# A change to a kernel

A Trainium2 kernel in raw Bass. Each change is traced through the code before it is run; then its result is given, and at the end why.

## The inputs

From the reference program:

~~~python
D_MODEL = 1024
BATCH = 1
SEQ = 1024
DEPTH = 2
PLE_DIM = 256
RET_HEADS = 6
RET_HEAD_DIM = 64
RET_WIDTH = RET_HEADS * RET_HEAD_DIM
POOL_WINDOWS = (2, 4, 8, 16)
POOL_GROUPS = len(POOL_WINDOWS)
POOL_GROUP_DIM = 64
POOL_WIDTH = POOL_GROUPS * POOL_GROUP_DIM
MLSTM_HEADS = 4
MLSTM_HEAD_DIM = 96
MLSTM_WIDTH = MLSTM_HEADS * MLSTM_HEAD_DIM
MLSTM_CONV = 4
MIX_WIDTH = RET_WIDTH + POOL_WIDTH + MLSTM_WIDTH
IN_WIDTH = 4 * RET_WIDTH + POOL_WIDTH + 4 * MLSTM_WIDTH + 2 * MLSTM_HEADS
CHUNK = 128
D_FF = -(-8 * D_MODEL // (3 * 256)) * 256
ROPE_BASE = 10000.0
EPS = 1e-6
kernel_name = "hybrid_retention_pool_mlstm_block"
_drawn_inputs = setup_inputs
def setup_inputs(seed: int = 0) -> dict:
    key = jax.random.key(seed)
    ks = jax.random.split(key, 24)
    f32 = jnp.float32
    def nrm(k, shape, scale):
        return jax.random.normal(k, shape, f32) * scale
    def gain(k, shape):
        return 1.0 + 0.05 * jax.random.normal(k, shape, f32)
    return {
        "x": nrm(ks[0], (BATCH, SEQ, D_MODEL), 1.0),
        "p": nrm(ks[1], (DEPTH, BATCH, SEQ, PLE_DIM), 1.0),
        "positions": jnp.broadcast_to(jnp.arange(SEQ, dtype=jnp.int32), (BATCH, SEQ)),
        "norm_mix": gain(ks[2], (DEPTH, D_MODEL)),
        "w_in": nrm(ks[3], (DEPTH, D_MODEL, IN_WIDTH), D_MODEL ** -0.5),
        "ret_gn": gain(ks[4], (DEPTH, RET_WIDTH)),
        "pool_w": nrm(ks[5], (DEPTH, POOL_GROUPS, POOL_GROUP_DIM, POOL_GROUP_DIM), POOL_GROUP_DIM ** -0.5),
        "pool_scale": gain(ks[6], (DEPTH, POOL_WIDTH)),
        "conv_w": nrm(ks[7], (DEPTH, MLSTM_CONV, 2 * MLSTM_WIDTH), MLSTM_CONV ** -0.5),
        "conv_b": nrm(ks[8], (DEPTH, 2 * MLSTM_WIDTH), 0.02),
        "b_igate": nrm(ks[9], (DEPTH, MLSTM_HEADS), 0.1),
        "b_fgate": jnp.broadcast_to(jnp.linspace(3.0, 6.0, MLSTM_HEADS, dtype=f32), (DEPTH, MLSTM_HEADS)) + nrm(ks[10], (DEPTH, MLSTM_HEADS), 0.1),
        "mlstm_gn": gain(ks[11], (DEPTH, MLSTM_WIDTH)),
        "w_out": nrm(ks[12], (DEPTH, MIX_WIDTH, D_MODEL), MIX_WIDTH ** -0.5),
        "norm_ffn": gain(ks[13], (DEPTH, D_MODEL)),
        "w_gate_up": nrm(ks[14], (DEPTH, D_MODEL, 2 * D_FF), D_MODEL ** -0.5),
        "w_down": nrm(ks[15], (DEPTH, D_FF, D_MODEL), D_FF ** -0.5),
        "norm_ple": gain(ks[16], (DEPTH, D_MODEL)),
        "w_ple_gate": nrm(ks[17], (DEPTH, D_MODEL, D_MODEL), D_MODEL ** -0.5),
        "w_ple_proj": nrm(ks[18], (DEPTH, PLE_DIM, D_MODEL), PLE_DIM ** -0.5),
        "norm_final": gain(ks[19], (D_MODEL,)),
    }
def setup_inputs(seed=0):
    import zlib
    import numpy as np
    out = dict(_drawn_inputs(seed))
    spreads = {}
    factors = {'conv_b': 4.099,
     'b_igate': 200.0,
     'mlstm_gn': 2.725,
     'norm_ple': 5.67,
     'ret_gn': 3.118,
     'pool_scale': 2.94}
    for name, (base, spread) in spreads.items():
        noise = np.random.default_rng([zlib.crc32(name.encode()), seed]).standard_normal(out[name].shape)
        drawn = base * np.exp(spread * noise) if base else spread * noise
        out[name] = __import__('jax').numpy.asarray(drawn.astype(out[name].dtype))
    for name, factor in factors.items():
        out[name] = (out[name] * factor).astype(out[name].dtype)
    return out
~~~

## The kernel

This version passes the check below. Parts that the changes do not touch are left out, as marked.

~~~python
from contextlib import ExitStack
import numpy as np
import concourse.bass as bass
from concourse import mybir
F32 = mybir.dt.float32
F32R = mybir.dt.float32r
I32 = mybir.dt.int32
ACT = mybir.ActivationFunctionType
ALU = mybir.AluOpType
AX = mybir.AxisListType
P = 128
D = 1024
S = 1024
HALF = 512
# ... lines 15 to 18 left out
RW = RH * RD
PAIRS = RW // P
PW = 256
MH, MD = 4, 96
MW = MH * MD
MC = MW // P
CONV = 4
CHUNK = 128
NCH = S // CHUNK
# ... lines 28 to 33 left out
NBS = FT - NSTD
PARTS = [range(0, 8), range(8, 14), range(14, 22)]
U_GATES, U_MQ, U_MK, U_MV, U_MO, U_RG, U_POOL, U_RET, U_OUT, U_FFN = 0, 1, 4, 7, 10, 13, 16, 18, 27, 35
U_DN = U_FFN + 2 * NSTD
U_PROJ = U_DN + 8 * len(PARTS)
U_GATE = U_PROJ + 2
UNITS = U_GATE + 8
RING = 3
# ... lines 42 to 60 stand in the diff
A_CB = A_CW + 6 * CONV
A_GB = A_CB + 6
A_RG = A_GB + 1
A_PS = A_RG + PAIRS
A_MG = A_PS + 2
A_PW = A_MG + MC
# ... lines 67 to 97 left out
    return P * len(PARTS[part_of(u)[0]]) if U_DN <= u < U_PROJ else 1024
FILL0 = [sum(unit_fills(v) for v in range(u)) for u in range(UNITS + 1)]
# ... lines 100 to 108 stand in the diff
    "turn": lambda p: [(("kz", p, 0), 0), (("kz", p, 1), 1), (("vt", p, 0), 2), (("vt", p, 1), 3)],
    "scores": lambda p: [(("rs", p, e, h), 2 * e + h) for h in range(2) for e in range(2)],
# ... lines 111 to 117 left out
def plan_aux():
    table, order, per_bank = {}, 0, [0] * 4
    for item in MACRO:
# ... lines 121 to 126 left out
        for name, bank in fills:
            table[name] = (bank, order, per_bank[bank])
            order += 1
# ... lines 130 to 136 stand in the diff
def plan_weights():
    loads, occupant, took, raw_before = [], [None] * 6, {}, {}
    at, unit_turn, block_turn, last_in = 0, 0, 0, [None] * 4
# ... lines 140 to 146 left out
    for L in range(DEPTH):
# ... lines 148 to 165 left out
ROW_OF = {key: t for t, (key, _) in enumerate(LOADS)}
def ring_slot(L, u):
    return TOOK[("unit", L, u)][0]
class Signal:
    def __init__(self, sem, per_layer, start=0):
        self.sem, self.per_layer, self.start = sem, per_layer, start
    def at(self, layer, k):
# ... lines 173 to 178 stand in the diff
        def sb(name, shape, dt=F32):
            return ctx.enter_context(nc.sbuf_tensor(name, shape, dt))[:]
        def sem(name):
            return ctx.enter_context(nc.semaphore(name))
        XB = 4 * KC * S
# ... lines 184 to 186 left out
        hh_at, hl_at, x_at, mix_at, w_at = [arena_at + i * XB for i in range(5)]
# ... lines 188 to 190 left out
        const = sb("const", [P, C_ALL])
# ... lines 192 to 197 left out
        rows = sb("rows", [P, 2, S])
        small = sb("small", [P, 64])
        zero1 = sb("zero1", [P, 1])
        def at(name, offset, shape, dt=F32):
            return nc.alloc_sbuf_tensor_at(name, shape, dt, offset=offset)[:]
        hh = at("h_hi", hh_at, [P, KC, S], F32R)
        hl = at("h_lo", hl_at, [P, KC, S], F32R)
        hl_whole = at("h_whole", hl_at, [P, KC, S])
        x = at("x", x_at, [P, KC, S])
# ... lines 207 to 228 stand in the diff
        rw = [at(f"ret_t{i}", w_at + gw * i, [P, S]) for i in range(7)]
        keep_w = at("ffn_bw", w_at, [P, 2, 4, HALF], F32R)
        keep_b_whole = at("ffn_b_whole", mix_at, [P, 4, 4, HALF])
        keep_w_whole = at("ffn_bw_whole", w_at, [P, 2, 4, HALF])
        plo_whole = at("p_whole", w_at + 8192, [P, 2, S])
        sqr = at("squares", w_at + 16384, [P, 2, HALF])
        sg = at("silu_g", w_at + 16384, [P, 2, HALF])
        acc = at("square_sum", w_at + 20480, [P, 2, HALF])
        act_t = at("act", w_at + 20480, [P, 2, 2, HALF])
        diag = at("diag", w_at + 24576, [P, 2, 4, P])
        s_one = at("w_sum", w_at + 28672, [P, HALF])
        phi = at("p_hi", w_at, [P, 2, S], F32R)
# ... lines 241 to 248 stand in the diff
        ones = const[:, C_ONE:C_ONE + P]
        eps_c, one_c = small[:, 0:1], small[:, 1:2]
        mprev = small[0:MH, 8:8 + NCH]
        rt_c, rc_c = small[:, 16:24], small[:, 24:32]
        den_c, mean_c = small[:, 32:36], small[:, 40:44]
        stat = sb("stat", [P, NCH, MH])
# ... lines 255 to 267 left out
        aux_done = Signal(sem("aux_done"), AUX_FILLS)
        aux_emptied = [Signal(sem(f"aux_emptied{b}"), AUX_PER_BANK[b], 1) for b in range(4)]
# ... lines 270 to 288 left out
        act_hi_made = Signal(sem("act_hi_made"), FT)
        act_ready = Signal(sem("act_ready"), FT)
# ... lines 291 to 297 stand in the diff
        rc_sig = Signal(sem("token_rstd"), 6)
        ml_rt = Signal(sem("ml_root"), 1)
        ret_rstd = Signal(sem("ret_rstd"), 2 * PAIRS)
        ret_sq = Signal(sem("ret_squares"), 2 * PAIRS)
# ... lines 302 to 307 left out
        vec_step = Signal(sem("vec_step"), VEC_STEPS)
# ... lines 309 to 326 left out
        def aux_at(L, name):
            return aux_done.at(L, AUX[name][1] + 1)
        def aux_read(name):
            return aux_emptied[AUX[name][0]].sem
        def aux_read_at(L, name):
            return aux_emptied[AUX[name][0]].at(L, AUX[name][2] + 1)
        def aux_free_at(L, name):
            return aux_emptied[AUX[name][0]].at(L, AUX[name][2])
        def mark_at(L, name):
            return vec_step.at(L, marks[name])
        def pbank(u, k):
            return proj[:, (FILL0[u] + k) % 4, :]
        def abank(name):
            return aux[:, AUX[name][0], :]
# ... lines 341 to 373 left out
        def banks_of(b):
            group = proj if (NBS - 1 - b) % 2 else aux
            first = (FILL0[U_DN] - 4) % 4 if group is proj else 0
# ... lines 377 to 382 stand in the diff
            return a11, a12, a11, s_one, a21, a12, a22
        def operand_slot(L, b, i):
            at6 = TOOK[("block", L, b, i)][0]
            o = slice(HALF * (at6 % 2), HALF * (at6 % 2) + HALF)
# ... lines 387 to 392 left out
        def _(v):
            steps = [0]
            def count(mark=None):
                steps[0] += 1
                if mark is not None:
                    marks[mark] = steps[0]
            def step_at(L, mark=None):
                count(mark)
                return vec_step.at(L, steps[0])
            def norm_rows(L, i, halves_of=(0, 1)):
                for h in halves_of:
                    v.wait_ge(aux_read(("sum", i, h)), aux_read_at(L, ("sum", i, h)))
# ... lines 405 to 458 left out
            def angles(turn):
# ... lines 460 to 469 left out
                to, quarter_turn = ((1, 0.0), (2, 0.25))[turn]
# ... lines 471 to 477 left out
            def evacuate(L, u, k):
                v.wait_ge(filled(u, k), filled_at(L, u, k))
                src, scale, sl = pbank(u, k), rstd[:, k, :], hs(k)
                if u == U_GATES:
                    src, scale, dst = src[0:64], scale[0:64], mix[0:64, 0, sl]
                elif u < U_MV:
                    dst = convraw[:, (u - U_MQ) % 2, CONV - 1 + HALF * k:CONV - 1 + HALF * k + HALF]
                elif u < U_MO:
                    j = u - U_MV
                    dst = vm[:, 4 * k:4 * k + 4, P * j:P * j + P]
                    src = src.rearrange("p (n c) -> p n c", c=P)
                    scale = scale.rearrange("p (n c) -> p n c", c=P)
                elif u < U_RG:
                    dst = mix[:, 5 + u - U_MO, sl]
                elif u < U_POOL:
                    dst = mix[:, u - U_RG, sl]
                elif u < U_RET:
                    dst = mix[:, 3 + u - U_POOL, sl]
                else:
                    p, w = divmod(u - U_RET, 3)
                    dst = rqkv[:, p % 2, w, sl]
                v.tensor_tensor(dst, src, scale, ALU.mult).then_inc(emptied[bank(u, k)].sem, 1)
            def conv(L, c):
                u = U_MQ + c
                if c == 0 and L > 0:
# ... lines 503 to 509 stand in the diff
                for t in (2, 1, 0):
                    v.scalar_tensor_tensor(dst, r[:, t:t + S], w[t], dst, ALU.mult, ALU.add).then_inc(vec_step.sem, 1)
                    v.wait_ge(vec_step.sem, step_at(L, ("conv", c) if t == 0 else None))
            def running(L, src, bufs, op):
                for i in range(7):
                    sh, dst = 1 << i, bufs[i % 2]
                    a = src.rearrange("p (n c) -> p n c", c=CHUNK)
                    o = dst.rearrange("p (n c) -> p n c", c=CHUNK)
# ... lines 518 to 526 left out
            def gate_rows_1(L):
                v.wait_ge(emptied[bank(U_GATES, 0)].sem, emptied_at(L, U_GATES, 0))
                v.wait_ge(emptied[bank(U_GATES, 1)].sem, emptied_at(L, U_GATES, 1))
                v.tensor_scalar(m_[1][R4], m_[0][32:32 + MH], par[32:32 + MH, A_GB:A_GB + 1], None, ALU.add).then_inc(vec_step.sem, 1)
# ... lines 531 to 538 left out
            def gate_rows_3(L):
                u, bc = rows[R4, 0, :], m_[3][R4]
                v.scalar_tensor_tensor(u, m_[0][R4], par[R4, A_GB:A_GB + 1], bc, ALU.add, ALU.subtract).then_inc(vec_step.sem, 1)
                v.wait_ge(vec_step.sem, step_at(L))
                running(L, u, [m_[4][R4], m_[2][R4]], ALU.max)
            def gate_rows_4(L):
                u, bc, cm = rows[R4, 0, :], m_[3][R4], m_[4][R4]
                bc3, cm3 = bc.rearrange(by_chunk, c=CHUNK), cm.rearrange(by_chunk, c=CHUNK)
                for n in range(NCH - 1):
                    v.scalar_tensor_tensor(mprev[:, n + 1:n + 2], mprev[:, n:n + 1], cm3[:, n, CHUNK - 1:],
                                           bc3[:, n, CHUNK - 1:], ALU.max, ALU.add).then_inc(vec_step.sem, 1)
                    v.wait_ge(vec_step.sem, step_at(L))
                mp = mprev.unsqueeze(2).to_broadcast([MH, NCH, CHUNK])
                big = m_[2][R4].rearrange(by_chunk, c=CHUNK)
# ... lines 553 to 559 stand in the diff
                v.wait_ge(vec_step.sem, step_at(L, "m_row"))
                v.tensor_tensor(m_[3][R4].rearrange(by_chunk, c=CHUNK), u.rearrange(by_chunk, c=CHUNK),
                                big[:, :, CHUNK - 1:].to_broadcast([MH, NCH, CHUNK]), ALU.subtract).then_inc(vec_step.sem, 1)
                v.wait_ge(vec_step.sem, step_at(L, "pw_log"))
            def gate_rows_5(L):
                v.wait_ge(row_act.sem, row_act.at(L, 3))
                v.tensor_scalar(rows[64:64 + MH, 0, :], m_[0][R4], MSCALE, None, ALU.mult).then_inc(vec_step.sem, 1)
                v.wait_ge(vec_step.sem, step_at(L))
# ... lines 568 to 620 stand in the diff
                                       dmat.rearrange("p h c -> p (h c)"), ALU.mult,
                                       ALU.mult).then_inc(aux_emptied[3].sem, 1)
            def ml_b(L, n):
                E = MD + 1
                v.wait_ge(aux_done.sem, aux_at(L, ("int", n)))
                v.tensor_tensor(tnum[:, :, :], abank(("int", n))[:, 0:MH * E].rearrange("p (h e) -> p h e", h=MH),
                                tt[:, n, 2, :].unsqueeze(2).to_broadcast([P, MH, E]),
                                ALU.mult).then_inc(aux_emptied[1].sem, 1)
                v.wait_ge(aux_read(("int", n)), aux_read_at(L, ("int", n)))
# ... lines 630 to 646 stand in the diff
                v.wait_ge(vec_step.sem, step_at(L))
                v.tensor_tensor(den_c, den_c, tt[:, n, 3, :], ALU.max).then_inc(vec_step.sem, 1)
# ... lines 649 to 652 left out
                v.tensor_tensor(hx, num[:, :, 0:MD], den_c.unsqueeze(2).to_broadcast([P, MH, MD]),
                                ALU.mult).then_inc(vec_step.sem, 1)
                v.wait_ge(vec_step.sem, step_at(L))
                v.tensor_reduce(mean_c, hx, AX.X, ALU.add).then_inc(vec_step.sem, 1)
                v.wait_ge(vec_step.sem, step_at(L))
                v.tensor_scalar(mean_c, mean_c, -1.0 / MD, None, ALU.mult).then_inc(vec_step.sem, 1)
                v.wait_ge(vec_step.sem, step_at(L))
                v.tensor_tensor(hx, hx, mean_c.unsqueeze(2).to_broadcast([P, MH, MD]), ALU.add).then_inc(vec_step.sem, 1)
                v.wait_ge(vec_step.sem, step_at(L))
                v.tensor_tensor(tnum[:, :, 0:MD], hx, hx, ALU.mult).then_inc(vec_step.sem, 1)
                v.wait_ge(vec_step.sem, step_at(L))
                v.tensor_reduce(stat[:, n, :], tnum[:, :, 0:MD], AX.X, ALU.add).then_inc(vec_step.sem, 1)
# ... lines 665 to 738 left out
            def turn(L, p):
                for h in range(2):
# ... lines 741 to 743 left out
                    dst = KZ[:, hs(h)].rearrange("p (n e d) -> p n e d", n=4, e=2)
# ... lines 745 to 752 left out
            def scores(L, p):
# ... lines 754 to 757 left out
                for h in range(2):
                    for e in range(2):
                        dst = SC0.rearrange("p (n c) -> p n c", c=P) if e == 0 else sc1[:, :, :]
# ... lines 761 to 1044 left out
        def _(a):
# ... lines 1046 to 1086 left out
            def load_pair(L, q, i):
                f = PARTS[q][2 * i]
                to = pair_place(i + 4 if q == 1 else i)[2]
# ... lines 1090 to 1102 left out
            def ffn_blocks(L):
                for b in range(NBS):
                    x_bank, z_bank, y_bank = banks_of(b)
                    last = b == NBS - 1
# ... lines 1107 to 1169 left out
            for c in range(KC):
                a.wait_ge(x_landed[c], 16)
                a.activation(hh[:, c, :], x[:, c, :], ACT.Copy, scale=mix_gain[:, c:c + 1]).then_inc(first_hi, 1)
# ... lines 1173 to 1175 left out
            for L in range(DEPTH):
# ... lines 1177 to 1181 left out
                for item in MACRO:
                    what, args = item[0], item[1:]
                    if what == "norm":
# ... lines 1185 to 1191 left out
                        if L == 0:
                            a.wait_ge(unit_done.sem, unit_done.at(L, 2))
                            for h in range(2):
                                a.dma_start(posi[64 * h:64 * h + 64, :],
# ... lines 1196 to 1201 stand in the diff
                            a.wait_ge(row_act.sem, row_act.at(L, 1))
# ... lines 1203 to 1208 stand in the diff
                            a.activation(rows[96:96 + MH, 0, :], mix[0:MH, 4, :], ACT.Exp,
                                         scale=-1.0).then_inc(row_act.sem, 1)
# ... lines 1211 to 1219 stand in the diff
                                    r = slice(64 * h, 64 * h + 64)
                                    a.activation(table[r, hs(h)], ang[r, 1 + i, :], ACT.Sin).then_inc(pre_act, 1)
                            for i, table in enumerate((sinT, cosT) if L == 0 else ()):
# ... lines 1223 to 1226 left out
                    elif what == "ml_cols":
                        for b in range(4):
                            a.wait_ge(aux_done.sem, aux_at(L, ("tt", b)))
# ... lines 1230 to 1238 stand in the diff
                        if n == 0:
# ... lines 1240 to 1248 stand in the diff
                            a.dma_start(turns_d, turns[:, :, :]).then_inc(turns_kept, 16)
                        for i, c in enumerate((5, 6, 7, 0, 1, 2)):
# ... lines 1251 to 1253 left out
                            a.activation(mix[:, c, :], mix[:, c, :], ACT.Sigmoid if i < 3 else ACT.Silu).then_inc(gated.sem, 1)
                        a.wait_ge(vec_step.sem, mark_at(L, ("ml_var", NCH - 1)))
                        a.activation(stat[:, :, :], stat[:, :, :], ACT.Sqrt, bias=eps_c,
                                     scale=1.0 / MD).then_inc(ml_rt.sem, 1)
                    elif what == "pool":
                        for j in range(2):
                            for h in range(2):
                                name = ("pm", j, h)
                                a.wait_ge(aux_done.sem, aux_at(L, name))
                                a.activation(mix[:, 3 + j, hs(h)], abank(name), ACT.Copy,
                                             scale=par[:, A_PS + j:A_PS + j + 1]).then_inc(aux_read(name), 1)
                    elif what == "turn":
                        p = args[0]
                        for h in range(2):
                            name = ("vt", p, h)
                            a.wait_ge(aux_done.sem, aux_at(L, name))
                            a.activation(VT[:, hs(h)], abank(name), ACT.Copy).then_inc(aux_read(name), 1)
                        if p == PAIRS - 1:
                            a.wait_ge(vec_step.sem, mark_at(L, ("cos_part", p, 0)))
# ... lines 1273 to 1370 left out
        def _(sp):
# ... lines 1372 to 1383 left out
        def _(g):
# ... lines 1385 to 1416 left out
            def block_operands(L, b):
                a11, a12, _, s1, a21, _, a22 = block_weights(L, b)
# ... lines 1419 to 1441 left out
        def _(pe):
# ... lines 1443 to 1449 left out
            def product(out, u, slot_w, col, ks, rhi, rlo, ready=None):
                last = None
                for i, (k, wk) in enumerate(ks):
                    if ready is not None:
                        ready(i, k)
                    last = three_passes(out, slot_w, wk + col, rhi(k), rlo(k), i == 0, i == len(ks) - 1)
# ... lines 1456 to 1585 left out
            for L in range(DEPTH):
                for item in MACRO:
# ... lines 1588 to 1601 left out
                    elif what == "ml_cols":
                        pe.wait_ge(vec_step.sem, mark_at(L, "rows_end"))
                        pe.wait_ge(row_act.sem, row_act.at(L, 5))
                        for b in range(4):
                            pe.wait_ge(aux_read(("tt", b)), aux_free_at(L, ("tt", b)))
                            for n in (2 * b, 2 * b + 1):
                                for s in range(2):
# ... lines 1609 to 1648 stand in the diff
                        cs, E = slice(P * n, P * n + P), MD + 1
                        pe.wait_ge(aux_read(("ms", n)), aux_read_at(L, ("ms", n)))
                        pe.wait_ge(aux_read(("tv", n)), aux_read_at(L, ("tv", n)))
                        pe.wait_ge(aux_read(("num", n)), aux_free_at(L, ("num", n)))
                        for h in range(MH):
                            ins = pe.matmul(abank(("num", n))[:, E * h:E * h + E], smat[:, h, :], vx[:, n % 2, h, :],
# ... lines 1655 to 1680 stand in the diff
                                name = ("yt", j, h)
                                pe.wait_ge(vec_step.sem, mark_at(L, ("ml_y", 4 * h + 3)))
                                pe.wait_ge(aux_read(name), aux_free_at(L, name))
                                for n in range(4):
                                    ins = pe.transpose(abank(name)[:, P * n:P * n + P], vm[:, 4 * h + n, P * j:P * j + P], ident)
                                ins.then_inc(aux_done.sem, 1)
                    elif what == "pool":
                        for j in range(2):
                            pe.wait_ge(vec_step.sem, mark_at(L, ("pooled", j)))
                            for h in range(2):
                                name = ("pm", j, h)
                                pe.wait_ge(aux_read(name), aux_free_at(L, name))
                                pe.matmul(abank(name), par[:, A_PW + P * j:A_PW + P * j + P],
                                                   mix[:, 3 + j, hs(h)], start=True, stop=True).then_inc(aux_done.sem, 1)
                    elif what == "rope":
                        p = args[0]
                        for w, nm in ((1, "pk"), (0, "pq")):
                            for h in range(2):
                                pe.wait_ge(emptied[bank(U_RET + 3 * p + w, h)].sem, emptied_at(L, U_RET + 3 * p + w, h))
                                pe.wait_ge(aux_read((nm, p, h)), aux_free_at(L, (nm, p, h)))
                                pe.matmul(abank((nm, p, h)), const[:, C_PERM:C_PERM + P],
                                                   rqkv[:, p % 2, w, hs(h)], start=True, stop=True).then_inc(aux_done.sem, 1)
                    elif what == "turn":
                        p = args[0]
                        for h in range(2):
                            name = ("kz", p, h)
                            pe.wait_ge(vec_step.sem, mark_at(L, ("roped", p, 1, h)))
# ... lines 1708 to 1832 left out
def constants():
# ... lines 1834 to 1847 left out
    for h in range(RH):
        rel = i[None, :] - i[:, None]
        c[:, C_DEC + P * h:C_DEC + P * h + P] = np.where(rel >= 0, RSCALE * gamma[h] ** np.maximum(rel, 0), 0.0)
        c[:, C_ZETA + h] = RSCALE * gamma[h] ** (CHUNK - 1 - i)
    for p in range(PAIRS):
# ... lines 1853 to 1867 stand in the diff
def pack_weights(w_in, w_out, w_gate_up, w_down, w_ple_gate, w_ple_proj):
# ... lines 1869 to 1872 left out
    def wide(u, w, row, col):
        out[ROW_OF[("unit", 0, u)]] = by_partition(w[row:row + 2 * P, col:col + HALF]).reshape(P, 1024)
# ... lines 1875 to 1917 left out
        after = f(norm_mix)[i + 1] if i + 1 < DEPTH else f(norm_final)
# ... lines 1919 to 1947 left out
~~~

## The check

Each version is built for the chip and then run in the instruction-level simulator with its race detector on. The run must end, and the outputs must be finite and agree with the reference within bounds. A version can fail by a data race, a semaphore race, a deadlock, NaN or inf, wrong values, a read of memory that it has not written, or a refusal by the build. The simulator fills memory that was never written with NaN and refuses most reads of bytes that still belong to an earlier tile.

## Change 1, to the kernel above

~~~diff
--- before.py
+++ after.py
@@ -42,19 +42,16 @@
 PRODUCTS = 7 * NBS
 M_A11, M_A12, M_S2, M_S1, M_S3, M_S4, M_A22 = range(7)
 BLOCKS = [(0, 0, 0, 96), (1, 0, 96, 128), (1, 1, 0, 64), (2, 1, 64, 128), (2, 2, 0, 32), (3, 2, 32, 128)]
-NB = len(BLOCKS)
 MIX_ORDER = [5, 6, 7, 3, 4, 0, 1, 2]
 EARLY = MIX_ORDER[:-1]
 C_ID, C_ONE, C_PERM, C_CEN, C_MEAN, C_NEG = [i * P for i in range(6)]
 C_DEC = 6 * P
 C_XI = C_DEC + RH * P
-C_SEL = C_XI + PAIRS * P
-C_ZETA = C_SEL + MH * P
+C_ZETA = C_XI + PAIRS * P
 C_GAM = C_ZETA + RH
 C_INVC = C_GAM + PAIRS
 C_INVW = C_INVC + 2 * 16
-C_BLK = C_INVW + 2
-C_PART = C_BLK + NB
+C_PART = C_INVW + 2
 C_ALL = C_PART + 1
 A_FFN, A_PLE, A_NEXT = 0, 8, 16
 A_CW = 24
@@ -100,9 +97,9 @@
 FILLS = FILL0[UNITS]
 FILLS_TOLD = FILLS - UNITS
 STAGE_FILLS = {
-    "ml_cols": lambda *a: [(("tt", b), b) for b in range(4)] + [(("so",), 0)],
-    "ml_a": lambda n: [(("tk", n), 0), (("tv", n), 1), (("mb", n), 2), (("ms", n), 3)],
-    "ml_b": lambda n: [(("num", n), 0), (("int", n), 1)] + ([(("kv0", n), 2), (("kv1", n), 3)] if n < NCH - 1 else []),
+    "ml_cols": lambda *a: [(("tt", b), b) for b in range(4)],
+    "ml_a": lambda n: [(("tk", n), 0), (("tv", n), 1), (("ms", n), 3)],
+    "ml_b": lambda n: [(("num", n), 0), (("int", n), 1)] + ([(("kv", n), 2)] if n < NCH - 1 else []),
     "ml_fin": lambda *a: [(("yt", j, h), (2 * j + h) % 4) for j in range(MC) for h in range(2)],
     "pool": lambda *a: [(("pm", j, h), 2 * j + h) for j in range(2) for h in range(2)],
     "rope": lambda p: [(("pk", p, 0), 0), (("pk", p, 1), 1), (("pq", p, 0), 2), (("pq", p, 1), 3)],
@@ -130,7 +127,7 @@
             per_bank[bank] += 1
     return table, order, per_bank
 AUX, AUX_FILLS, AUX_PER_BANK = plan_aux()
-VEC_STEPS = 348
+VEC_STEPS = 283
 OUT_LAST = [m for m in range(4, KC)] + [m for m in range(4)]
 FFN_PIECES = [(c, h) for c in range(KC) for h in range(2) if h == 0 or c % 2] + [(c, 1) for c in range(0, KC, 2)]
 PLE_PIECES = [(c, h) for c in range(4, KC) for h in range(2)] + [(c, h) for h in range(2) for c in range(4)]
@@ -173,6 +170,7 @@
         return layer * self.per_layer + (k + self.start)
 def build(nc, w_d, x_d, p_d, pos_d, const_d, par_d, early_d, out_d):
     spill_d = nc.dram_tensor("x_spill", (P, KC, S), F32, kind="Internal").ap()
+    rows_d = nc.dram_tensor("rows_spill", (MH, S + NCH), F32, kind="Internal").ap()
     act_d = nc.dram_tensor("act_spill", (P, FT, S), F32, kind="Internal").ap()
     turns_d = nc.dram_tensor("turns_spill", (P, 2, S), F32, kind="Internal").ap()
     with ExitStack() as ctx:
@@ -207,22 +205,22 @@
         mix = at("mix", mix_at, [P, KC, S])
         keep_b = at("ffn_b", mix_at, [P, 4, 4, HALF], F32R)
         pp = at("ple_in", mix_at, [P, KC, S])
-        qk = at("ml_qk", x_at, [P, 6, S])
+        qk = at("ml_qk", x_at, [P, 2 * MH, S])
         gw = 4 * S
         t_at = x_at + 6 * gw
-        dmat = at("ml_d", t_at, [P, MH, P])
-        smat = at("ml_s", t_at + 2048, [P, MH, P])
-        num = at("ml_num", t_at + 4096, [P, MH, MD + 1])
-        tnum = at("ml_tmp", t_at + 5664, [P, MH, MD + 1])
         pool_t = at("pool_t", t_at, [P, 2, S])
         vm = at("ml_v", w_at, [P, NCH, MW])
         convraw = at("conv_raw", w_at + 12288, [P, 2, S + CONV - 1])
-        kw = at("ml_kw", w_at + 12288, [P, NB, P])
-        cst = at("ml_c", w_at + 15360, [P, 2, NB, MD + 1])
-        tt = at("ml_cols", w_at + 20032, [P, NCH, 5, MH])
-        so6 = at("ml_so", w_at + 20672, [P, NB, NCH])
-        vx = at("ml_vx", w_at + 20864, [P, 2, MH, MD + 1])
-        km = at("ml_km", w_at + 23968, [P, 2, NB, P])
+        ctmp = at("conv_out", w_at + 20544, [P, 2, S])
+        kw = at("ml_kw", w_at + 12288, [P, MH, MD])
+        cst = at("ml_c", w_at + 13824, [P, 2, MH, MD + 1])
+        tt = at("ml_cols", w_at + 16960, [P, NCH, 5, MH])
+        so4 = at("ml_so", w_at + 17600, [P, MH, NCH])
+        vx = at("ml_vx", w_at + 17728, [P, 2, MH, MD + 1])
+        dmat = at("ml_d", w_at + 20864, [P, MH, P])
+        smat = at("ml_s", w_at + 22912, [P, MH, P])
+        num = at("ml_num", w_at + 24960, [P, MH, MD + 1])
+        tnum = at("ml_tmp", w_at + 26528, [P, MH, MD + 1])
         rqkv = at("ret_qkv", x_at, [P, 2, 3, S])
         sc1 = at("ret_s1", t_at, [P, NCH, P])
         rst = at("ret_state", t_at + gw, [P, NCH, RD])
@@ -241,8 +239,8 @@
         plo = at("p_lo", w_at + 8192, [P, 2, S], F32R)
         psg = at("ple_sig", w_at, [P, 2, HALF])
         pt = at("ple_t", w_at + 4096, [P, 2, HALF])
-        ang = at("ang", t_at, [P, 4, HALF])
-        posi = at("posi", t_at + 3 * 2048, [P, HALF], I32)
+        ang = at("ang", mix_at + 6 * 4 * S, [P, 4, HALF])
+        posi = at("posi", mix_at + 6 * 4 * S + 3 * 2048, [P, HALF], I32)
         proj = ctx.enter_context(nc.psum_tensor("proj", [P, 4, HALF], F32))
         aux = ctx.enter_context(nc.psum_tensor("aux", [P, 4, HALF], F32))
         ident = const[:, C_ID:C_ID + P]
@@ -291,7 +289,11 @@
         turns_kept, turns_back = sem("turns_kept"), sem("turns_back")
         h_hi = Signal(sem("h_hi_made"), 64)
         h_ready = Signal(sem("h_ready"), 64)
-        silu_made = Signal(sem("qk_ready"), 6)
+        silu_made = Signal(sem("qk_ready"), 2 * MH)
+        heads_moved = [Signal(sem(f"heads_moved{i}"), 96) for i in range(2)]
+        rows_kept, ends_spread = Signal(sem("rows_kept"), 32), Signal(sem("ends_spread"), 16 * MH)
+        d_rows = Signal(sem("d_rows_landed"), 16 * MH * NCH)
+        d_log = Signal(sem("d_log_made"), NCH)
         row_act = Signal(sem("row_funcs"), 5)
         d_exp = Signal(sem("d_exp"), NCH)
         gated = Signal(sem("gate_funcs"), 6)
@@ -377,6 +379,8 @@
             return [group[:, (first + k) % 4, :] for k in range(3)]
         def halves(tile):
             return tile[:, 0:HALF], tile[:, HALF:2 * HALF]
+        def moved_at(L, c):
+            return heads_moved[c % 2].at(L, 32 * (c // 2 + 1))
         raws = [raw[:, 0, :], raw[:, 1, :], cosT, sinT]
         def block_weights(L, b):
             (a11, a12), (a21, a22) = [halves(raws[LANDED[("block", L, b, tile)][0]]) for tile in range(2)]
@@ -503,7 +507,9 @@
                     v.wait_ge(spilled, L * 16)
                 v.wait_ge(emptied[bank(u, 0)].sem, emptied_at(L, u, 0))
                 v.wait_ge(emptied[bank(u, 1)].sem, emptied_at(L, u, 1))
-                r, dst = convraw[:, c % 2, :], qk[:, c, :]
+                r, dst = convraw[:, c % 2, :], ctmp[:, c % 2, :]
+                if c >= 2:
+                    v.wait_ge(heads_moved[c % 2].sem, moved_at(L, c - 2))
                 w = [par[:, A_CW + CONV * c + t:A_CW + CONV * c + t + 1] for t in range(CONV)]
                 v.tensor_scalar(dst, r[:, 3:3 + S], w[3], par[:, A_CB + c:A_CB + c + 1], ALU.mult, ALU.add).then_inc(vec_step.sem, 1)
                 v.wait_ge(vec_step.sem, step_at(L))
@@ -553,7 +559,7 @@
                 v.tensor_tensor(big, mp, cm3, ALU.max).then_inc(vec_step.sem, 1)
                 v.wait_ge(vec_step.sem, step_at(L))
                 v.tensor_scalar(rows[32:32 + MH, 0, :], m_[2][R4], -1.0, None, ALU.mult).then_inc(vec_step.sem, 1)
-                v.wait_ge(vec_step.sem, step_at(L))
+                v.wait_ge(vec_step.sem, step_at(L, "minus_big"))
                 v.tensor_tensor(m_[1][R4].rearrange(by_chunk, c=CHUNK), mp, big, ALU.subtract).then_inc(vec_step.sem, 1)
                 v.wait_ge(vec_step.sem, step_at(L, "inter_log"))
                 v.tensor_tensor(m_[4][R4], bc, m_[2][R4], ALU.add).then_inc(vec_step.sem, 1)
@@ -568,53 +574,32 @@
                 v.tensor_copy(rows[32:32 + MH, 1, 0:NCH],
                               m_[0][R4].rearrange(by_chunk, c=CHUNK)[:, :, CHUNK - 1]).then_inc(vec_step.sem, 1)
                 v.wait_ge(vec_step.sem, step_at(L, "rows_end"))
-            def key_blocks(L, n):
-                if n >= 2:
-                    v.wait_ge(aux_done.sem, aux_at(L, ("ms", n - 2)))
-                for j in range(MC):
-                    b = slice(2 * j, 2 * j + 2)
-                    v.tensor_tensor(km[:, n % 2, b, :], qk[:, 3 + j:4 + j, P * n:P * n + P].to_broadcast([P, 2, P]),
-                                    const[:, C_BLK + 2 * j:C_BLK + 2 * j + 2].unsqueeze(2).to_broadcast([P, 2, P]),
-                                    ALU.mult).then_inc(vec_step.sem, 1)
-                    count(("key_blocks", n))
             def ml_a(L, n):
                 if n == 0:
                     if L == 0:
                         v.wait_ge(pre_act, 4)
-                    v.wait_ge(silu_made.sem, silu_made.at(L, 6))
-                    key_blocks(L, 0)
-                    v.memset(kw[:, :, :], 0.0).then_inc(vec_step.sem, 1)
-                    v.wait_ge(vec_step.sem, step_at(L))
+                    v.wait_ge(silu_made.sem, silu_made.at(L, 2 * MH))
                     v.memset(cst[:, 0, :, :], 0.0).then_inc(vec_step.sem, 1)
                     v.wait_ge(vec_step.sem, step_at(L, "c_zero"))
                     v.memset(vx[:, :, :, MD:MD + 1], 1.0).then_inc(vec_step.sem, 1)
                     v.wait_ge(vec_step.sem, step_at(L, "vx_ones"))
                     for b in range(4):
                         v.wait_ge(aux_read(("tt", b)), aux_read_at(L, ("tt", b)))
-                    v.wait_ge(aux_read(("so",)), aux_read_at(L, ("so",)))
+                    v.wait_ge(ends_spread.sem, ends_spread.at(L, 16 * MH))
                 v.wait_ge(aux_done.sem, aux_at(L, ("tk", n)))
                 if n > 0:
-                    v.wait_ge(aux_done.sem, aux_at(L, ("kv1", n - 1)))
-                for b, (h, j, r0, r1) in enumerate(BLOCKS):
-                    ins = v.tensor_scalar(kw[:, b, r0:r1], abank(("tk", n))[:, P * j + r0:P * j + r1],
-                                          tt[:, n, 4, h:h + 1], None, ALU.mult)
-                    if b < NB - 1:
-                        ins.then_inc(vec_step.sem, 1)
-                        count(("kw_first", n))
-                    else:
-                        ins.then_inc(aux_emptied[0].sem, 1)
-                v.wait_ge(aux_done.sem, aux_at(L, ("mb", n)))
-                mb = abank(("mb", n)).rearrange("p (h c) -> p h c", h=MH)
-                if n < NCH - 1:
-                    key_blocks(L, n + 1)
+                    v.wait_ge(aux_done.sem, aux_at(L, ("kv", n - 1)))
+                v.tensor_tensor(kw[:, :, :], abank(("tk", n))[:, 0:MW].rearrange("p (h d) -> p h d", h=MH),
+                                tt[:, n, 4, :].unsqueeze(2).to_broadcast([P, MH, MD]), ALU.mult).then_inc(aux_emptied[0].sem, 1)
+                v.wait_ge(d_rows.sem, d_rows.at(L, 16 * MH * (n + 1)))
                 for h in range(MH):
-                    ins = v.scalar_tensor_tensor(dmat[:, h, :], mb[:, h, :], tt[:, n, 0, h:h + 1],
+                    ins = v.scalar_tensor_tensor(dmat[:, h, :], dmat[:, h, :], tt[:, n, 0, h:h + 1],
                                                  const[:, C_NEG:C_NEG + P], ALU.add, ALU.add)
                     if h < MH - 1:
                         ins.then_inc(vec_step.sem, 1)
                         count()
                     else:
-                        ins.then_inc(aux_emptied[2].sem, 1)
+                        ins.then_inc(d_log.sem, 1)
                 v.wait_ge(aux_done.sem, aux_at(L, ("ms", n)))
                 v.wait_ge(d_exp.sem, d_exp.at(L, n + 1))
                 v.scalar_tensor_tensor(smat.rearrange("p h c -> p (h c)"), abank(("ms", n)), MSCALE,
@@ -630,17 +615,14 @@
                 v.tensor_tensor(num[:, :, :], abank(("num", n))[:, 0:MH * E].rearrange("p (h e) -> p h e", h=MH),
                                 tnum[:, :, :], ALU.add).then_inc(aux_emptied[0].sem, 1)
                 if n < NCH - 1:
-                    a, b = cst[:, n % 2, :, :], cst[:, (n + 1) % 2, :, :]
+                    a, b = cst[0:MD, n % 2, :, :], cst[0:MD, (n + 1) % 2, :, :]
                     if n > 0:
-                        v.wait_ge(aux_read(("kv0", n - 1)), aux_read_at(L, ("kv0", n - 1)))
-                        v.wait_ge(aux_read(("kv1", n - 1)), aux_read_at(L, ("kv1", n - 1)))
-                    v.tensor_tensor(b, a, so6[:, :, n:n + 1].to_broadcast([P, NB, E]), ALU.mult).then_inc(vec_step.sem, 1)
+                        v.wait_ge(aux_read(("kv", n - 1)), aux_read_at(L, ("kv", n - 1)))
+                    v.tensor_tensor(b, a, so4[0:MD, :, n:n + 1].to_broadcast([MD, MH, E]), ALU.mult).then_inc(vec_step.sem, 1)
                     v.wait_ge(vec_step.sem, step_at(L))
-                    for i in range(2):
-                        v.wait_ge(aux_done.sem, aux_at(L, (f"kv{i}", n)))
-                        v.tensor_tensor(b[:, 3 * i:3 * i + 3, :], b[:, 3 * i:3 * i + 3, :],
-                                        abank((f"kv{i}", n))[:, 0:3 * E].rearrange("p (b e) -> p b e", b=3),
-                                        ALU.add).then_inc(aux_emptied[2 + i].sem, 1)
+                    v.wait_ge(aux_done.sem, aux_at(L, ("kv", n)))
+                    v.tensor_tensor(b, b, abank(("kv", n))[0:MD, 0:MH * E].rearrange("p (h e) -> p h e", h=MH),
+                                    ALU.add).then_inc(aux_emptied[2].sem, 1)
                 v.wait_ge(aux_read(("num", n)), aux_read_at(L, ("num", n)))
                 den3 = den_c.unsqueeze(2)
                 v.scalar_tensor_tensor(den3, num[:, :, MD:E], -1.0, num[:, :, MD:E], ALU.mult, ALU.max).then_inc(vec_step.sem, 1)
@@ -1196,6 +1178,14 @@
                                             pos_d[hs(h)].partition_broadcast(64)).then_inc(pos_landed, 16)
                     elif what == "unit":
                         u = args[0]
+                        if U_MQ < u <= U_MV:
+                            c = u - U_MQ - 1
+                            a.wait_ge(vec_step.sem, mark_at(L, ("conv", c)))
+                            for h, j, r0, r1 in BLOCKS:
+                                if j == c % MC:
+                                    to = P * j + r0 - MD * h
+                                    a.dma_start(qk[to:to + r1 - r0, MH * (c // MC) + h, :],
+                                                ctmp[r0:r1, c % 2, :]).then_inc(heads_moved[c % 2].sem, 16)
                         if u == U_MQ + 1:
                             a.wait_ge(vec_step.sem, mark_at(L, "neg_abs"))
                             a.activation(mix[0:MH, 3, :], mix[0:MH, 3, :], ACT.Exp).then_inc(row_act.sem, 1)
@@ -1203,6 +1193,8 @@
                             a.activation(mix[0:MH, 3, :], mix[0:MH, 3, :], ACT.Ln,
                                          bias=one_c[0:MH]).then_inc(row_act.sem, 1)
                         if u == U_MV + 1:
+                            a.wait_ge(vec_step.sem, mark_at(L, "minus_big"))
+                            a.dma_start(rows_d[:, 0:S], rows[32:32 + MH, 0, :]).then_inc(rows_kept.sem, 16)
                             a.wait_ge(vec_step.sem, mark_at(L, "inter_log"))
                             a.activation(mix[0:MH, 0, :], mix[0:MH, 1, :], ACT.Exp).then_inc(row_act.sem, 1)
                             a.wait_ge(vec_step.sem, mark_at(L, "m_row"))
@@ -1211,9 +1203,18 @@
                             a.wait_ge(vec_step.sem, mark_at(L, "pw_log"))
                             a.activation(rows[0:MH, 1, :], mix[0:MH, 3, :], ACT.Exp).then_inc(row_act.sem, 1)
                         if u == U_MV + 2:
-                            for c in range(6):
-                                a.wait_ge(vec_step.sem, mark_at(L, ("conv", c)))
-                                a.activation(qk[:, c, :], qk[:, c, :], ACT.Silu).then_inc(silu_made.sem, 1)
+                            for i in range(2 * MH):
+                                for c in range(MC * (i // MH), MC * (i // MH) + min(i % MH, MC - 1) + 1):
+                                    a.wait_ge(heads_moved[c % 2].sem, moved_at(L, c))
+                                a.activation(qk[0:MD, i, :], qk[0:MD, i, :], ACT.Silu).then_inc(silu_made.sem, 1)
+                            a.wait_ge(rows_kept.sem, rows_kept.at(L, 16))
+                            for h in range(MH):
+                                a.dma_start(dmat[:, h, :], rows_d[h, 0:P].partition_broadcast(P)).then_inc(d_rows.sem, 16)
+                            a.wait_ge(vec_step.sem, mark_at(L, "rows_end"))
+                            a.dma_start(rows_d[:, S:S + NCH], rows[32:32 + MH, 1, 0:NCH]).then_inc(rows_kept.sem, 16)
+                            a.wait_ge(rows_kept.sem, rows_kept.at(L, 32))
+                            for h in range(MH):
+                                a.dma_start(so4[:, h, :], rows_d[h, S:S + NCH].partition_broadcast(P)).then_inc(ends_spread.sem, 16)
                             for i, table in enumerate((sinT, cosT) if L == 0 else ()):
                                 a.wait_ge(trig_step, 9 + 7 * i)
                                 for h in range(2):
@@ -1230,9 +1231,6 @@
                             src = abank(("tt", b)).rearrange("p (n q h) -> p n q h", n=2, q=8)
                             a.activation(tt[:, 2 * b:2 * b + 2, :, :], src[:, :, 0:5, 0:MH],
                                          ACT.Copy).then_inc(aux_emptied[b].sem, 1)
-                        a.wait_ge(aux_done.sem, aux_at(L, ("so",)))
-                        a.activation(so6.rearrange("p b n -> p (b n)"), abank(("so",))[:, 0:NB * NCH],
-                                     ACT.Copy).then_inc(aux_emptied[0].sem, 1)
                     elif what == "ml_a":
                         n = args[0]
                         a.wait_ge(aux_done.sem, aux_at(L, ("tv", n)))
@@ -1240,9 +1238,13 @@
                             a.wait_ge(vec_step.sem, mark_at(L, "vx_ones"))
                         a.activation(vx[:, n % 2, :, 0:MD], abank(("tv", n))[:, 0:MW].rearrange("p (h d) -> p h d", h=MH),
                                      ACT.Copy).then_inc(aux_emptied[1].sem, 1)
-                        a.wait_ge(aux_read(("mb", n)), aux_read_at(L, ("mb", n)))
+                        a.wait_ge(d_log.sem, d_log.at(L, n + 1))
                         a.activation(dmat.rearrange("p h c -> p (h c)"), dmat.rearrange("p h c -> p (h c)"),
                                      ACT.Exp).then_inc(d_exp.sem, 1)
+                        if n < NCH - 1:
+                            a.wait_ge(aux_read(("ms", n)), aux_read_at(L, ("ms", n)))
+                            for h in range(MH):
+                                a.dma_start(dmat[:, h, :], rows_d[h, P * (n + 1):P * (n + 2)].partition_broadcast(P)).then_inc(d_rows.sem, 16)
                     elif what == "gate_funcs":
                         if L == 0:
                             a.wait_ge(trig_spread, 64)
@@ -1609,40 +1611,26 @@
                                     o = (n % 2) * 256 + s * P
                                     ins = pe.transpose(abank(("tt", b))[:, o:o + P], rows[:, s, P * n:P * n + P], ident)
                             ins.then_inc(aux_done.sem, 1)
-                        pe.wait_ge(aux_read(("so",)), aux_free_at(L, ("so",)))
-                        for i, (h, *_) in enumerate(BLOCKS):
-                            ins = pe.matmul(abank(("so",))[:, NCH * i:NCH * i + NCH],
-                                            const[32:32 + MH, C_SEL + P * h:C_SEL + P * h + P],
-                                            rows[32:32 + MH, 1, 0:NCH], start=True, stop=True)
-                        ins.then_inc(aux_done.sem, 1)
                     elif what == "ml_a":
                         n = args[0]
                         cs = slice(P * n, P * n + P)
                         if n == 0:
-                            pe.wait_ge(silu_made.sem, silu_made.at(L, 6))
+                            pe.wait_ge(silu_made.sem, silu_made.at(L, 2 * MH))
                             for u in range(U_MV, U_MO):
                                 pe.wait_ge(emptied[bank(u, 0)].sem, emptied_at(L, u, 0))
                                 pe.wait_ge(emptied[bank(u, 1)].sem, emptied_at(L, u, 1))
                         pe.wait_ge(aux_read(("tk", n)), aux_free_at(L, ("tk", n)))
-                        for j in range(MC):
-                            ins = pe.transpose(abank(("tk", n))[:, P * j:P * j + P], qk[:, 3 + j, cs], ident)
+                        for h in range(MH):
+                            ins = pe.transpose(abank(("tk", n))[:, MD * h:MD * h + MD], qk[0:MD, MH + h, cs], ident[0:MD, 0:MD])
                         ins.then_inc(aux_done.sem, 1)
                         pe.wait_ge(aux_read(("tv", n)), aux_free_at(L, ("tv", n)))
                         for j in range(MC):
                             ins = pe.transpose(abank(("tv", n))[:, P * j:P * j + P], vm[:, n, P * j:P * j + P], ident)
                         ins.then_inc(aux_done.sem, 1)
-                        pe.wait_ge(aux_read(("mb", n)), aux_free_at(L, ("mb", n)))
+                        pe.wait_ge(aux_read(("ms", n)), aux_free_at(L, ("ms", n)))
                         for h in range(MH):
-                            ins = pe.matmul(abank(("mb", n))[:, P * h:P * h + P],
-                                            const[32:32 + MH, C_SEL + P * h:C_SEL + P * h + P],
-                                            rows[32:32 + MH, 0, cs], start=True, stop=True)
-                        ins.then_inc(aux_done.sem, 1)
-                        pe.wait_ge(aux_read(("ms", n)), aux_free_at(L, ("ms", n)))
-                        pe.wait_ge(vec_step.sem, mark_at(L, ("key_blocks", n)))
-                        for b, (h, j, *_) in enumerate(BLOCKS):
-                            ins = pe.matmul(abank(("ms", n))[:, P * h:P * h + P], km[:, n % 2, b, :], qk[:, j, cs],
-                                            start=b == 0 or BLOCKS[b - 1][0] != h,
-                                            stop=b == NB - 1 or BLOCKS[b + 1][0] != h)
+                            ins = pe.matmul(abank(("ms", n))[:, P * h:P * h + P], qk[0:MD, MH + h, cs], qk[0:MD, h, cs],
+                                            start=True, stop=True)
                         ins.then_inc(aux_done.sem, 1)
                     elif what == "ml_b":
                         n = args[0]
@@ -1655,26 +1643,21 @@
                                             start=True, stop=True)
                         ins.then_inc(aux_done.sem, 1)
                         if n > 0:
-                            pe.wait_ge(aux_read(("kv0", n - 1)), aux_read_at(L, ("kv0", n - 1)))
-                            pe.wait_ge(aux_read(("kv1", n - 1)), aux_read_at(L, ("kv1", n - 1)))
+                            pe.wait_ge(aux_read(("kv", n - 1)), aux_read_at(L, ("kv", n - 1)))
                         else:
                             pe.wait_ge(vec_step.sem, mark_at(L, "c_zero"))
                         pe.wait_ge(aux_read(("int", n)), aux_free_at(L, ("int", n)))
-                        for b, (h, j, *_) in enumerate(BLOCKS):
-                            ins = pe.matmul(abank(("int", n))[:, E * h:E * h + E], qk[:, j, cs], cst[:, n % 2, b, :],
-                                            start=b == 0 or BLOCKS[b - 1][0] != h,
-                                            stop=b == NB - 1 or BLOCKS[b + 1][0] != h)
+                        for h in range(MH):
+                            ins = pe.matmul(abank(("int", n))[:, E * h:E * h + E], qk[0:MD, h, cs], cst[0:MD, n % 2, h, :],
+                                            start=True, stop=True)
                         ins.then_inc(aux_done.sem, 1)
                         if n < NCH - 1:
-                            pe.wait_ge(vec_step.sem, mark_at(L, ("kw_first", n)))
                             pe.wait_ge(aux_read(("tk", n)), aux_read_at(L, ("tk", n)))
-                            for i in range(2):
-                                pe.wait_ge(aux_read((f"kv{i}", n)), aux_free_at(L, (f"kv{i}", n)))
-                                for b in range(3):
-                                    h = BLOCKS[3 * i + b][0]
-                                    ins = pe.matmul(abank((f"kv{i}", n))[:, E * b:E * b + E], kw[:, 3 * i + b, :],
-                                                    vx[:, n % 2, h, :], start=True, stop=True)
-                                ins.then_inc(aux_done.sem, 1)
+                            pe.wait_ge(aux_read(("kv", n)), aux_free_at(L, ("kv", n)))
+                            for h in range(MH):
+                                ins = pe.matmul(abank(("kv", n))[0:MD, E * h:E * h + E], kw[:, h, :],
+                                                vx[:, n % 2, h, :], start=True, stop=True)
+                            ins.then_inc(aux_done.sem, 1)
                     elif what == "ml_fin":
                         for j in range(MC):
                             for h in range(2):
@@ -1853,15 +1836,11 @@
         g = gamma[2 * p + i // RD]
         c[:, C_XI + P * p:C_XI + P * p + P] = g[:, None] ** (i[None, :] + 1)
         c[:, C_GAM + p] = g ** CHUNK
-    for h in range(MH):
-        c[32 + h, C_SEL + P * h:C_SEL + P * h + P] = 1.0
     for j in range(2):
         w = np.array([2.0, 4.0, 8.0, 16.0])[2 * j + i // 64]
         c[:, C_INVC + 16 * j:C_INVC + 16 * j + 16] = 1.0 / np.minimum(np.arange(1, 17)[None, :], w[:, None])
         c[:, C_INVW + j] = 1.0 / w
     c[:, C_PART] = 1.0 / D
-    for b, (_, _, first, last) in enumerate(BLOCKS):
-        c[first:last, C_BLK + b] = 1.0
     return c.astype(np.float32)
 def by_partition(a):
     return np.ascontiguousarray(np.moveaxis(a.reshape((-1, P) + a.shape[1:]), 0, 1))
~~~

### Trace

1. The diff in order.
   - Constants: `C_SEL`, `C_BLK` and `NB` go; `C_ZETA` and `C_PART` slide down.
   - `STAGE_FILLS`: "so" and "mb" go; "kv0"/"kv1" become "kv" in bank 2.
   - `VEC_STEPS`: 348 becomes 283.
   - New DRAM tensor `rows_d`, [4, 1032].
   - Layout: `qk` has 8 chunks; `ctmp` is new; `kw`, `cst`, `tt`, `so4`, `vx`, `dmat`, `smat`, `num`, `tnum` are replaced in the w area; `ang`/`posi` move to mix chunks 6 and 7.
   - Semaphores: `heads_moved` (two), `rows_kept`, `ends_spread`, `d_rows`, `d_log`; `silu_made` counts 8.
   - Vector: conv writes `ctmp`; mark "minus_big"; ml_a without key blocks; ml_b with one kv.
   - Scalar: head-moving DMAs, row spills, broadcasts into `dmat` and `so4`.
   - Tensor: per-head products with K = 96; the host fill loses two tables.

2. `VEC_STEPS`. Removed counts: `key_blocks` 3 per chunk × 8 = 24; the `kw` memset 1; "kw_first" 5 × 8 = 40. Total 65, and 348 − 65 = 283. "minus_big" only names an existing step. The count agrees.

3. Head moves. `to = P * j + r0 - MD * h` gives: (0,0,0,96) to 0:96; (1,0,96,128) to 0:32; (1,1,0,64) to 32:96; (2,1,64,128) to 0:64; (2,2,0,32) to 64:96; (3,2,32,128) to 0:96. Every head's 96 rows are written exactly once. Silu of head i waits for c up to `min(i % MH, MC - 1)`: head 1 waits for c 0 and 1, head 3 for c 0 to 2. All bytes in `qk[0:MD, i, :]` have a writer, and no reader goes past partition 96.

4. Can `heads_moved` be met by the wrong DMA? Each c issues two DMAs, 32 counts. Semaphore 0 carries c = 0, 2, 4, so 96 per layer. The Trainium skill's DMA page warns that two DMAs in flight on one semaphore can fill each other's counts. Here conv(2) runs `v.wait_ge(heads_moved[c % 2].sem, moved_at(L, c - 2))`, i.e. 32, before it writes, and the DMA for c = 2 waits for the conv(2) mark. Thus the pair for c = 0 has fully landed before the next pair starts; both DMAs of one pair are awaited together. The same wait protects `ctmp[:, c%2]` from overwrite. In layer 1, conv(0) follows the layer 0 silu waits through `silu_made`. Closed.

5. `rows_kept`, `ends_spread`, `d_rows`. The first spill raises `rows_kept` to 16, which is awaited before the `dmat` broadcasts; the second is issued only after that and is awaited at 32. `d_rows` gets 64 per chunk, 512 per layer; the batch for n+1 waits for `aux_read(("ms", n))`, which the vector engine raises after `d_rows` reached 64(n+1). No batches share a flight. For n = 7 no batch is issued, so the layer ends on 512. In layer 1, `rows_d` is rewritten after "minus_big" of layer 1, which the vector engine reaches only after consuming the 512 of layer 0.

6. Overlaps in the w area. `convraw` spans 12288 to 20504, `ctmp` 20544 to 28736. `kw` ends at 13824, `cst` at 16928, `tt` at 17600, `so4` at 17728, `vx` at 20832, `dmat` at 22912, `smat` at 24960, `num` at 26512, `tnum` at 28080. The first `dmat` DMA lies inside `ctmp`: is a head move still reading? The silu loop on the same queue has awaited all six c before it. The same waits imply all conv reads of `convraw` are done, which clears `so4`. The vector memsets of `cst` and `vx` wait `silu_made` 8. `ctmp` spills 64 bytes past 28672 into `s_one`, a feed-forward tile of another phase. `acc` and `diag` are overlaid from conv onward; acc must have been consumed for rstd before any evacuation. The users of `diag` are not printed.

7. The x area. `qk` fills exactly 8 × 4096 = 32768 bytes, the size of x. In layer 1 conv(0) waits `spilled`; in both layers it waits units emptied, which needs all operands and rstd made from x. The DMA into `qk` follows that conv. `pool_t` now lies on key heads 2 and 3: it formerly lay on `dmat` and `smat`, so the vector engine's pool work comes after the chunk loop, and its ml_a(7) waits `("ms", 7)`, after which no key read remains. `rqkv` over heads 0 to 5 follows the `("int", 7)` wait.

8. `ang` in mix 6 and 7. The evacuation of `U_MO + 1` writes `mix[:, 6]`, and Sin on the scalar engine reads `ang[r, 1 + i, :]` at unit `U_MV + 2`. Can the write overtake? The printed order is `v.wait_ge(pre_act, 4)` in ml_a(0). It closes the hazard if ml_a(0) precedes the evacuation of unit 11. The MACRO list is left out; ml_a(0) on the tensor engine needs only the units up to `U_MO`, which fits that place but does not prove it.

9. ml_a and ml_b. The broadcast gives `dmat[p, h, :]` = row h at chunk n, the value the old selector product gave. Three adds count on `vec_step`, the fourth on `d_log`; the vector queue is strict FIFO per the Trainium skill's TensorE page. Exp waits `d_log` n+1, then `smat` waits `d_exp`, then the next broadcast waits that read. `kw` for n waits kv(n−1) done. `cst` ping-pong: writing slot (n+1)%2 follows int(n) done, hence int(n−1); int(n) waits kv(n−1) read. The tensor engine fills tk, tv, ms, num, int, kv, the table's order.

10. Operand legality. kv writes `[0:MD, E * h ...]` up to column 388 in one bank, each head `start=True`; the starts clear bits, not data, and nothing accumulates. The transposes have K = 96 with `ident[0:MD, 0:MD]` and give [128, 96]. All new slices start at partition 0. `partition_broadcast` of a 1-D row matches the `pos_d` use. No new engine touches PSUM.

11. Cycles. The scalar engine now waits ("conv", 0) before the Exp at `U_MQ + 1`. If the vector engine awaited `row_act` 2 before conv(0), both would stop; that order is left out. At `U_MV + 2` it waits "rows_end", which needs only `row_act` 3, given at `U_MV + 1`. There the printed order is acyclic.

12. Balance. Counts, head geometry, semaphore targets and overlays all agree on the printed lines. The riskiest new access is the Sin read of `ang` in mix 6 against the evacuation of `U_MO + 1`, closed by `v.wait_ge(pre_act, 4)` given the likely order; second is the conv wait's place in the scalar queue. The forecast is a pass.

Verdict before the run: it passes the check (chance of passing: 75 in 100).

### Result

The version passed the check. It also gave the right result on a Trainium2 chip.

## Why change 1 passed

A near version failed with a data race:

~~~text
RaceCondition: Single-core race (core 0)
WRITE(ml_vx_65) without proper synchronization with prior op READ(conv_out_60) that updates heads_moved0 to 176, but this WRITE only waited on heads_moved0 >= 160. The prior op is SDMA packets on HWDGE queue of Activation (qActDynamicHW) engines 0,1,2,3,4,5,6,7,8,9,10,11,12,13,14,15 (#116 on engine 0).
Prior Instruction I-5655 : ACT DMACopy wait:S[vec_step]>=336 out=[dt.float32@ml_qk_56_set+267264:[[8192, 64], [1, 1024]]] in=[dt.float32@conv_out_60_set:[[2048, 64], [1, 1024]]] queue=qActDynamicHW mode=Copy oob_is_err=True cce_op=AluOpType.bypass single_packet=False ant_dge_precooked=False  update:S[heads_moved0]+=16
[cut]
~~~

From that version to this one:

~~~diff
--- before.py
+++ after.py
@@ -579,4 +579,5 @@
                     if L == 0:
                         v.wait_ge(pre_act, 4)
+                    v.wait_ge(silu_made.sem, silu_made.at(L, 2 * MH))
                     v.memset(cst[:, 0, :, :], 0.0).then_inc(vec_step.sem, 1)
                     v.wait_ge(vec_step.sem, step_at(L, "c_zero"))
~~~

The delicate place is the reuse of the bytes of `ctmp`. `ctmp` starts at `w_at + 20544` and its slot 0 may still be read by the head-moving DMA of c = 4 when the Vector engine reaches `ml_a` with n = 0. `vx` spans 17728 to 20832, so its last 288 bytes lie on that slot, and `v.memset(vx[:, :, :, MD:MD + 1], 1.0)` writes there.

The message shows what happens without `v.wait_ge(silu_made.sem, silu_made.at(L, 2 * MH))`. In layer 1 `heads_moved0` stands at 96 from layer 0; c = 0 brings 128, c = 2 brings 160, and the two DMAs of c = 4 bring 176 and 192. The Vector engine's own last wait on that semaphore is `moved_at(L, c - 2)` in conv(4), which is 160. So the DMA that reaches 176 (64 rows, to offset 267264 of `qk`: partition 32 of chunk 5, which is key head 1) was unordered with the memset.

With the line, the eight SiLU increments follow the Scalar engine's waits on every c, including 192 for c = 4. The deciding rule is the message's: an engine's write over bytes that a DMA reads must be ordered after that DMA's completion, here by a wait, its own or one that reaches it through another engine's increments, that covers that DMA's full count. The Trainium skill's DMA page says the same of completion counts.

The trace in hindsight. The forecast was right. Step 6 decided it, by listing the overlap ranges and "The vector memsets of `cst` and `vx` wait `silu_made` 8", the wait whose lack made the near version race.

Step 10 is false in "All new slices start at partition 0": the new DMA slices include `rows[32:32 + MH, 0, :]`, and every head move but that of head 0 starts at 32, 64 or 96 in `ctmp` or `qk`. Step 1 is loose in "per-head products with K = 96": the new kv product takes `kw[:, h, :]`, so it contracts over 128 partitions.

Step 8 rested on the left-out MACRO order, and step 11 on the left-out place of the `row_act` wait. The pass settles both doubts for this simulator run: no race on `ang` and no deadlock occurred.

To carry over. When a new staging buffer is drained by DMAs and other tiles are laid over its bytes, check that the first write to each such tile follows a wait that covers the last DMA read, and not only the previous reuse of the slot.
